# A change to a kernel

A Trainium2 kernel in Tile for eight cores. Each change is traced through the code before it is run; then its result is given, and at the end why.

## The inputs

From the reference program:

~~~python
D_MODEL = 1024
BATCH = 1
SEQ = 1024
DEPTH = 1
CHUNK = 64
N_META = 16
EPS = 1e-6
POOL_GROUPS = 4
POOL_WINDOWS = (2, 4, 8, 16)
POOL_WIDTH = D_MODEL // 4
POOL_GDIM = POOL_WIDTH // POOL_GROUPS
CONV_WIDTH = D_MODEL // 4
CONV_KSIZE = 31
FOX_HEADS = 8
FOX_HEAD_DIM = 64
FOX_WIDTH = FOX_HEADS * FOX_HEAD_DIM
Q_BLOCK = 128
N_BRANCH = 3
IN_SPLITS = (POOL_WIDTH, CONV_WIDTH, CONV_WIDTH, FOX_WIDTH, FOX_WIDTH, FOX_WIDTH, FOX_HEADS, N_BRANCH * D_MODEL)
N_IN = sum(IN_SPLITS)
N_GROUPS = 4
EXPERTS_PER_GROUP = 4
N_EXPERTS = N_GROUPS * EXPERTS_PER_GROUP
TOP_K = 2
EXPERT_HIDDEN = D_MODEL // 4
kernel_name = "hybrid_pool_conv_fox_hmoe_meta"
_drawn_inputs = setup_float32
def setup_float32(seed: int = 0) -> dict:
    key = jax.random.key(0)
    ks = jax.random.split(key, 32)
    f32 = jnp.float32
    nrm = lambda k, shape, s: (jax.random.normal(k, shape, f32) * s).astype(f32)
    D = D_MODEL
    return {
        "x": nrm(ks[0], (BATCH, SEQ, D), 1.0),
        "meta": nrm(ks[1], (N_META, D), 1.0),
        "norm1_g": 1.0 + nrm(ks[2], (DEPTH, D), 0.02),
        "w_in": nrm(ks[3], (DEPTH, D, N_IN), D ** -0.5),
        "b_forget": jax.random.uniform(ks[4], (DEPTH, FOX_HEADS), f32, 1.0, 6.0),
        "pool_w": nrm(ks[5], (DEPTH, POOL_GROUPS, POOL_GDIM, POOL_GDIM), POOL_GDIM ** -0.5),
        "pool_b": nrm(ks[6], (DEPTH, POOL_GROUPS, POOL_GDIM), 0.01),
        "pool_scale": 1.0 + nrm(ks[7], (DEPTH, POOL_WIDTH), 0.1),
        "conv_w": nrm(ks[8], (DEPTH, CONV_KSIZE, CONV_WIDTH), CONV_KSIZE ** -0.5),
        "conv_b": nrm(ks[9], (DEPTH, CONV_WIDTH), 0.01),
        "conv_ln_g": 1.0 + nrm(ks[10], (DEPTH, CONV_WIDTH), 0.02),
        "conv_ln_b": nrm(ks[11], (DEPTH, CONV_WIDTH), 0.01),
        "w_out_a": nrm(ks[12], (DEPTH, POOL_WIDTH, D), POOL_WIDTH ** -0.5),
        "w_out_b": nrm(ks[13], (DEPTH, CONV_WIDTH, D), CONV_WIDTH ** -0.5),
        "w_out_c": nrm(ks[14], (DEPTH, FOX_WIDTH, D), FOX_WIDTH ** -0.5),
        "w_o": nrm(ks[15], (DEPTH, D, D), D ** -0.5),
        "norm2_g": 1.0 + nrm(ks[16], (DEPTH, D), 0.02),
        "router_g": nrm(ks[17], (DEPTH, D, N_GROUPS), D ** -0.5),
        "router_g_b": nrm(ks[18], (DEPTH, N_GROUPS), 0.01),
        "router_e": nrm(ks[19], (DEPTH, D, N_EXPERTS), D ** -0.5),
        "router_e_b": nrm(ks[20], (DEPTH, N_EXPERTS), 0.01),
        "exp_w1": nrm(ks[21], (DEPTH, N_EXPERTS, D, EXPERT_HIDDEN), D ** -0.5),
        "exp_w3": nrm(ks[22], (DEPTH, N_EXPERTS, D, EXPERT_HIDDEN), D ** -0.5),
        "exp_w2": nrm(ks[23], (DEPTH, N_EXPERTS, EXPERT_HIDDEN, D), EXPERT_HIDDEN ** -0.5),
        "final_g": 1.0 + nrm(ks[24], (D,), 0.02),
    }
def setup_float32(seed=0):
    import zlib
    import numpy as np
    out = dict(_drawn_inputs(seed))
    spreads = {}
    factors = {'norm1_g': 2.754,
     'pool_b': 23.799,
     'conv_b': 5.543,
     'conv_ln_g': 16.46,
     'conv_ln_b': 32.451,
     'router_g_b': 20.557,
     'router_e_b': 43.311,
     'final_g': 8.083,
     'norm2_g': 6.217}
    for name, (base, spread) in spreads.items():
        noise = np.random.default_rng([zlib.crc32(name.encode()), seed]).standard_normal(out[name].shape)
        drawn = base * np.exp(spread * noise) if base else spread * noise
        out[name] = __import__('jax').numpy.asarray(drawn.astype(out[name].dtype))
    for name, factor in factors.items():
        out[name] = (out[name] * factor).astype(out[name].dtype)
    return out
def setup_inputs():
    return {k: jnp.asarray(v).astype(jnp.bfloat16) for k, v in setup_float32(0).items()}
~~~

## The kernel

This version passes the check below. Parts that the changes do not touch are left out, as marked.

~~~python
import numpy as np
import concourse.bass as bass
import concourse.tile as tile
from concourse import mybir
from concourse.libnrt import PhysicalAddress, get_dma_mask_from_physical, logical_to_physical_core_id
F32 = mybir.dt.float32
BF = mybir.dt.bfloat16
HF = mybir.dt.float16
ALU = mybir.AluOpType
ACT = mybir.ActivationFunctionType
AX = mybir.AxisListType
GROUPS = [list(range(8))]
EPS = 1e-6
CAP = 64
LIM = CAP
NEG = -1e30
def input_shard_spec():
    return {}
def kernel(tc, ins, outs):
    nc = tc.nc
    out = outs[0]
    from contextlib import ExitStack
    with ExitStack() as es:
        P = es.enter_context(tc.sbuf_pool(name="sb", bufs=1))
        PR = es.enter_context(tc.sbuf_pool(name="rot", bufs=2))
# ... lines 26 to 28 left out
        def T(shape, dt, name, tag=None):
            return P.tile(shape, dt, name=name, tag=tag or name)
        def A2(dt=F32):
            n = 1024 if dt == F32 else 2048
            return psA.tile([128, n], dt, name="pa", tag="pa")
        def B1(dt=F32):
            n = 512 if dt == F32 else 1024
            return psB.tile([128, n], dt, name="pb", tag="pb")
        def C1(dt=F32):
            n = 512 if dt == F32 else 1024
            return psC.tile([128, n], dt, name="pc", tag="pc")
        mm = nc.tensor.matmul
        V, S, G = nc.vector, nc.scalar, nc.gpsimd
# ... lines 42 to 44 left out
        id_f = T([128, 128], F32, "id_f")
        id_b = T([128, 128], BF, "id_b")
# ... lines 47 to 62 left out
        G.affine_select(out=id_f[:], in_=ones_f[:], pattern=[[-1, 128]], compare_op=ALU.is_equal, fill=0.0, base=0, channel_multiplier=1)
        V.tensor_copy(id_b[:], id_f[:])
        V.tensor_copy(id_h[:], id_f[:])
        SYNC = mybir.DependencyInfo(mybir.DependencyClass.Sync, mybir.DependencyReason.DATA)
        chain = []
        def load(dst, src, depth=2):
            d = nc.sync.dma_start(out=dst, in_=src)
            if len(chain) >= depth:
                tc.add_manual_dep(d.ins, chain[-depth].ins.name, SYNC, reason="paced loads")
            chain.append(d)
            return d
        x_all = T([128, 8, 1024], BF, "x_all", "w_o")
        x_own = T([128, 1024], BF, "x_own")
        x_hal = T([32, 1024], BF, "x_hal")
        x_meta = T([16, 1024], BF, "x_meta")
        hm_src = T([32, 1024], BF, "hm_src")
        hmask = T([32, 2], F32, "hmask")
# ... lines 80 to 92 left out
        S.dma_start(out=stage1[:], in_=ins["norm1_g"][0].rearrange("(c p) -> c p", p=128))
        S.dma_start(out=x_meta[:], in_=ins["meta"][:, :])
        for q in range(3):
            nc.sync.dma_start(out=w_own[:, :, q * 64:(q + 1) * 64], in_=wi[:, :, bass.ds(pid * 64 + 768 + q * 512, 64)])
        with nc.allow_non_contiguous_dma(reason="one forget column"):
# ... lines 98 to 124 left out
        load(w_oa, ins["w_out_a"][0].rearrange("(k p) n -> p k n", p=128))
        load(w_ob, ins["w_out_b"][0].rearrange("(k p) n -> p k n", p=128))
        load(w_oc[:], ins["w_out_c"][0].rearrange("(k p) n -> p k n", p=128))
        wov = ins["w_o"][0].rearrange("(k p) n -> p k n", p=128)
        load(w_o[:, 0:4], wov[:, 0:4])
        load(w_o[:, 4:8], wov[:, 4:8])
        load(g2bc[:], ins["norm2_g"][0].partition_broadcast(128))
        e13 = T([128, 2, 2, 8, 256], BF, "e13", "w_g0")
        e1, e3 = e13[:, 0], e13[:, 1]
        e2 = T([128, 2, 2, 1024], BF, "e2", "w_oab")
        for e in range(2):
            load(e1[:, e], ins["exp_w1"][0, bass.ds(pid + 8 * e, 1)].rearrange("a (k p) n -> p (a k) n", p=128))
            load(e3[:, e], ins["exp_w3"][0, bass.ds(pid + 8 * e, 1)].rearrange("a (k p) n -> p (a k) n", p=128))
        for e in range(2):
            load(e2[:, e], ins["exp_w2"][0, bass.ds(pid + 8 * e, 1)].rearrange("a (k p) n -> p (a k) n", p=128))
        fgbc = T([128, 1024], BF, "fgbc", "wos")
        load(fgbc[:], ins["final_g"][:].partition_broadcast(128))
        G.affine_select(out=tri[:], in_=ones_f[:], pattern=[[1, 128]], compare_op=ALU.is_ge, fill=0.0, base=0, channel_multiplier=-1)
        G.affine_select(out=cmask[:], in_=cmask[:], pattern=[[-1, 128]], compare_op=ALU.is_ge, fill=NEG, base=0, channel_multiplier=1)
        G.affine_select(out=cmaskT[:], in_=cmaskT[:], pattern=[[1, 128]], compare_op=ALU.is_ge, fill=NEG, base=0, channel_multiplier=-1)
        G.iota(iota[:], pattern=[[1, CAP]], base=128, channel_multiplier=0, allow_small_or_imprecise_dtypes=True)
        V.tensor_tensor(out=stri[:], in0=tri[:], in1=id_f[:], op=ALU.subtract)
        pwarm = A2()
        for i in range(6):
            mm(pwarm[:, 0:128], id_f[:], id_f[:], start=True, stop=True, skip_group_check=True)
        def warm(n):
            for _ in range(n):
                mm(pwarm[:, 512:1024], id_b[:], id_b[:].unsqueeze(1).to_broadcast([128, 4, 128]), start=True, stop=True, skip_group_check=True)
        def rsqrt(dst, src, n, scale, w=1):
            t = P.tile([128, w], F32, name="rs_t%d" % rsqrt.k)
            rsqrt.k += 1
            V.tensor_scalar(out=t[0:n], in0=src, scalar1=scale, scalar2=EPS, op0=ALU.mult, op1=ALU.add)
            G.tensor_tensor(out=dst, in0=t[0:n], in1=mhalf[0:n, 0:w], op=ALU.pow)
        rsqrt.k = 0
        vecT = T([128, 128], F32, "vecT")
        pv = B1(BF)
        nc.tensor.transpose(pv[:, 0:8], stage1[:], id_b[0:8, 0:8])
        g1T = T([128, 8], F32, "g1T")
        V.tensor_copy(g1T[:], pv[:, 0:8])
        def vec(nme, i):
            if nme == "norm1_g":
                return g1T[:, i:i + 1]
            k = rows[nme] + i
            return vecT[:, k:k + 1]
        wq = T([128, 8, 194], HF, "wq")
        wl = T([128, 8, 128], HF, "wl")
        wt32 = T([128, 8, 193], F32, "wt32", "t1")
        g1b = g1T[:].unsqueeze(2)
        xT = T([128, 8, 1040], BF, "xT")
        junk = T([128, 1024], BF, "junk")
        junk2 = T([128, 1024], BF, "junk2")
        ss = T([128, 12], F32, "ss")
        V.memset(ss[:, 8:9], 1.0)
        rstd_a = T([128, 9], F32, "rstd_a")
        qT = T([97, 1024], HF, "qT")
        kT = T([97, 1040], HF, "kT")
        V.memset(qT[64:96, :], 8.0)
        V.memset(kT[64:96, :], 0.0)
        V.memset(kT[96:97, :], 8.0)
        vt = T([128, 9, 66], HF, "vt")
        V.memset(vt[:, :, 64:66], 1.0)
        rep = T([128, 1040], F32, "rep")
# ... lines 187 to 192 left out
        def xpose(s):
            px = C1(BF) if s % 2 else B1(BF)
            pxv = px[:].rearrange("p (k t) -> p k t", k=8)
            for k in range(8):
                nc.tensor.transpose(pxv[:, k, :], x_all[:, s, k * 128:(k + 1) * 128], id_b[:])
            V.tensor_copy(xT[:, :, s * 128:(s + 1) * 128], pxv)
        def square(s, e):
            if e is S:
                S.activation(junk[:], x_all[:, s, :], ACT.Square, accum_out=ss[:, s:s + 1])
            else:
                e.scalar_tensor_tensor(out=junk2[:], in0=x_all[:, s, :], scalar=1.0, in1=x_all[:, s, :], op0=ALU.mult, op1=ALU.mult,
                                       accum_out=ss[:, s:s + 1])
        pqks = {}
        reps = {}
        def qk_mm(h, c0, c1, i_):
            n = c1 - c0
            if i_ == 0:
                pqks[h] = A2()
            for k in range(8):
                mm(pqks[h][:, 0:n], (wq, wl)[i_][:, k, 0:128], xT[:, k, c0:c1], start=(i_ == 0 and k == 0), stop=(i_ == 1 and k == 7))
        rstd_b = T([128, 9, 2], BF, "rstd_b")
        def rstd_pair(a, b):
            V.tensor_copy(rstd_b[:, a:b, 0], rstd_a[:, a:b])
            V.tensor_tensor(out=rstd_b[:, a:b, 1], in0=rstd_a[:, a:b], in1=rstd_b[:, a:b, 0], op=ALU.subtract)
        def rep_mm(h, c0, c1):
            prep_ = C1()
            for s in range(c0 // 128, (c1 + 127) // 128):
                n = min(128, c1 - s * 128)
                for i in range(2):
                    mm(prep_[:, s * 128 - c0:s * 128 - c0 + n], rstd_b[0:n, s, i:i + 1].to_broadcast([n, 128]), id_b[0:n, 0:n], start=(i == 0),
                       stop=(i == 1), skip_group_check=True)
            S.copy(rep[:, c0:c1], prep_[:, 0:c1 - c0])
        def qk_out(h, c0, c1):
            n = c1 - c0
            V.tensor_tensor(out=kT[0:64, c0:c1], in0=pqks[h][64:128, 0:n], in1=rep[64:128, c0:c1], op=ALU.mult)
            if h < 2:
                V.tensor_tensor(out=qT[0:64, c0:c1], in0=pqks[h][0:64, 0:n], in1=rep[0:64, c0:c1], op=ALU.mult)
        pvs = {}
        def vproj(t0, t1_):
            pvs[t0] = B1()
            for s in range(t0, t1_):
                n = 128 if s < 8 else 16
                for k in range(8):
                    mm(pvs[t0][0:n, (s - t0) * 66:(s - t0) * 66 + 66], xT[:, k, s * 128:s * 128 + n], wq[:, k, 128:194], start=(k == 0), stop=(k == 7),
                       skip_group_check=True)
        def vout(t0, t1_):
            pv3 = pvs[t0][:, 0:330].rearrange("p (a b) -> p a b", a=5)
            parts = [(128, t0, min(t1_, 8))] + ([(16, 8, 9)] if t1_ == 9 else [])
            for n, a_, b_ in parts:
                rb_ = rstd_a[0:n, a_:b_].unsqueeze(2)
                V.tensor_tensor(out=zt[0:n, a_:b_, :], in0=pv3[0:n, a_ - t0:b_ - t0, 64:66], in1=rb_.to_broadcast([n, b_ - a_, 2]), op=ALU.mult)
            c = slice(t0, t1_)
            V.scalar_tensor_tensor(out=z[:, c], in0=zt[:, c, 0], scalar=bfo[:], in1=zt[:, c, 1], op0=ALU.add, op1=ALU.add)
            V.tensor_scalar(out=zm[:, c], in0=z[:, c], scalar1=0.0, scalar2=None, op0=ALU.min)
            V.scalar_tensor_tensor(out=za[:, c], in0=zm[:, c], scalar=2.0, in1=z[:, c], op0=ALU.mult, op1=ALU.subtract)
            vout.last = G.tensor_tensor(out=za[:, c], in0=ebase[:, c], in1=za[:, c], op=ALU.pow)
            S.activation(za[:, c], za[:, c], ACT.Ln, bias=1.0)
        def vcopy(t0, t1_):
            pv3 = pvs[t0][:, 0:330].rearrange("p (a b) -> p a b", a=5)
            for n, a_, b_ in [(128, t0, min(t1_, 8))] + ([(16, 8, 9)] if t1_ == 9 else []):
                rb_ = rstd_a[0:n, a_:b_].unsqueeze(2)
                V.tensor_tensor(out=vt[0:n, a_:b_, 0:64], in0=pv3[0:n, a_ - t0:b_ - t0, 0:64], in1=rb_.to_broadcast([n, b_ - a_, 64]), op=ALU.mult)
        uh = T([128, 8, 160], HF, "uh")
        ul = T([128, 8, 160], HF, "ul")
        rstd = T([128, 1], F32, "rstd")
        rstd_h = T([32, 1], F32, "rstd_h")
        scn = T([128, 8], F32, "scn")
        F9 = T([128, 9], F32, "F9")
        F27 = T([128, 9, 2], HF, "F27")
        ET = mybir.EngineType
        tmp_h = T([128, 8, 160], F32, "tmp_h", "th")
        hal, hal2 = x_hal, hm_src
        xTo = T([128, 8, 128], BF, "xTo")
        rbs = T([128, 160], F32, "rbs", "dif")
        with tc.manual_schedule(engines={ET.PE, ET.Activation, ET.DVE, ET.Pool}):
            V.tensor_tensor(out=wt32[:], in0=w_own[:, :, 0:193], in1=g1b.to_broadcast([128, 8, 193]), op=ALU.mult)
            S.copy(wq[:, :, 0:193], wt32[:])
            warm(10)
            xpose(0)
            xpose(1)
            square(0, S)
            square(1, S)
            V.tensor_tensor(out=wq[:, :, 193:194], in0=wt32[:, :, 192:193], in1=wq[:, :, 192:193], op=ALU.subtract)
            G.tensor_tensor(out=wl[:], in0=wt32[:, :, 0:128], in1=wq[:, :, 0:128], op=ALU.subtract)
            warm(2)
            xpose(2)
            xpose(3)
            square(2, S)
            square(3, V)
            pxo = C1(BF)
            for k in range(8):
                nc.tensor.transpose(pxo[:, k * 128:(k + 1) * 128], x_own[:, k * 128:(k + 1) * 128], id_b[:])
            V.tensor_tensor(out=tmp_h[:, :, 32:160], in0=pxo[:].rearrange("p (k t) -> p k t", k=8), in1=g1b.to_broadcast([128, 8, 128]), op=ALU.mult)
            V.tensor_copy(xTo[:], pxo[:].rearrange("p (k t) -> p k t", k=8))
            qk_mm(0, 0, 512, 0)
            rsqrt(rstd_a[:, 0:4], ss[:, 0:4], 128, 1.0 / 1024, 4)
            xpose(4)
            xpose(5)
# ... lines 291 to 293 left out
            xpose(7)
            px2 = C1(BF)
            px2v = px2[:, 0:128].rearrange("p (k t) -> p k t", k=8)
            for k in range(8):
                nc.tensor.transpose(px2v[:, k, :], x_meta[:, k * 128:(k + 1) * 128], id_b[0:16, 0:16])
            V.tensor_copy(xT[:, :, 1024:1040], px2v)
            S.activation(junk[0:16], x_meta[:], ACT.Square, accum_out=ss[0:16, 8:9])
            square(7, S)
            rstd_pair(0, 4)
            vproj(0, 4)
            vproj(4, 9)
            vout(0, 4)
            square(6, V)
            rsqrt(rstd_a[:, 4:9], ss[:, 4:9], 128, 1.0 / 1024, 5)
            qk_mm(0, 0, 512, 1)
            rep_mm(0, 0, 512)
            vcopy(0, 4)
            rstd_pair(4, 9)
            rep_mm(1, 512, 1024)
            rep_mm(2, 1024, 1040)
            vout(4, 9)
            qk_out(0, 0, 512)
            vcopy(4, 9)
            qk_mm(1, 512, 1024, 0)
            V.tensor_tensor(out=lf[:], in0=zm[:], in1=za[:], op=ALU.subtract)
            V.tensor_tensor_scan(out=scn[:], data0=ones_f[:, 0:8], data1=lf[:, 0:8], initial=0.0, op0=ALU.mult, op1=ALU.add)
            V.tensor_scalar(out=hal2[:], in0=hm_src[:], scalar1=hmask[:, 1:2], scalar2=None, op0=ALU.mult)
            V.scalar_tensor_tensor(out=hal[:], in0=x_hal[:], scalar=hmask[:, 0:1], in1=hal2[:], op0=ALU.mult, op1=ALU.add)
            pF = B1()
            mm(pF[:, 0:9], tri[:], lf[:], start=True, stop=False, skip_group_check=True)
            mm(pF[:, 0:8], ones_f[0:16, :], lf[0:16, 8:9].to_broadcast([16, 8]), start=False, stop=False, skip_group_check=True)
            mm(pF[:, 1:8], ones_f[:], scn[:, 0:7], start=False, stop=True, skip_group_check=True)
            V.tensor_scalar(out=F9[:], in0=pF[:, 0:9], scalar1=-1.0, scalar2=60000.0, op0=ALU.mult, op1=ALU.min)
            V.tensor_copy(F27[:, :, 0], F9[:])
            V.tensor_tensor(out=F27[:, :, 1], in0=F9[:], in1=F27[:, :, 0], op=ALU.subtract)
            S.activation(lnw[:], za[:, 8:9], ACT.Exp)
            S.activation(junk[0:32], hal[:], ACT.Square, accum_out=ss[0:32, 10:11])
            S.activation(junk[:], x_own[:], ACT.Square, accum_out=ss[:, 9:10])
            qk_mm(1, 512, 1024, 1)
            qk_mm(2, 1024, 1040, 0)
            qk_mm(2, 1024, 1040, 1)
            pN = B1(HF)
            for s in range(8):
                nc.tensor.transpose(pN[0:2, s * 128:s * 128 + 128], F27[:, s, :], id_h[:])
            pN2 = B1(HF)
            nc.tensor.transpose(pN2[0:2, 0:16], F27[0:16, 8, :], id_h[0:16, 0:16])
            V.tensor_tensor(out=kT[0:64, 1024:1040], in0=pqks[2][64:128, 0:16], in1=rep[64:128, 1024:1040], op=ALU.mult)
            V.tensor_tensor(out=kT[0:64, 512:1024], in0=pqks[1][64:128, 0:512], in1=rep[64:128, 512:1024], op=ALU.mult)
            S.copy(kT[64:66, 0:512], pN[0:2, 0:512])
            S.copy(kT[64:66, 512:1024], pN[0:2, 512:1024])
            V.tensor_copy(kT[64:66, 1024:1040], pN2[0:2, 0:16])
            V.tensor_tensor(out=qT[0:64, 512:1024], in0=pqks[1][0:64, 0:512], in1=rep[0:64, 512:1024], op=ALU.mult)
            rsqrt(rstd_h[:], ss[0:32, 10:11], 32, 1.0 / 1024)
            rsqrt(rstd[:], ss[:, 9:10], 128, 1.0 / 1024)
            pxh = C1(BF)
            for k in range(8):
                nc.tensor.transpose(pxh[:, k * 32:(k + 1) * 32], hal[:, k * 128:(k + 1) * 128], id_b[0:32, 0:32])
        late = []
        for g in range(4):
            c, h = g // 2, g % 2
            late.append(lambda c=c, h=h, g=g: G.dma_start(out=pw[h * 64:h * 64 + 64, c, h * 64:h * 64 + 64], in_=ins["pool_w"][0, g]))
        late.append(lambda: G.dma_start(out=rb_g[:, 0:4], in_=ins["router_g_b"][0].partition_broadcast(128)))
        late.append(lambda: G.dma_start(out=rb_g[:, 4:20], in_=ins["router_e_b"][0].partition_broadcast(128)))
        oS = T([128, 8, 104], HF, "oS")
        gw32 = T([128, 8, 20], F32, "gw32")
        gwr = T([128, 8, 40], HF, "gwr")
        wosT = T([128, 8, 128], BF, "wosT", "junk2")
        lw = T([128, 80], F32, "lw")
        worf = T([128, 20], F32, "worf")
# ... lines 363 to 366 left out
        nm16 = T([128, 8], HF, "nm16")
        oR = T([128, 8, 104], HF, "oR")
        den = T([128, 8, 1], F32, "den")
        ab = T([128, 2, 160], F32, "ab")
        th = T([128, 2, 160], F32, "th2")
        glu = T([128, 2, 160], F32, "glu")
        pab = {}
        def ab_mm(ch, i_):
            if i_ == 0:
                pab[ch] = B1() if ch == 4 else C1()
            for k in range(8):
                mm(pab[ch][:, 0:160], w_ab[:, k, ch * 128:(ch + 1) * 128], (uh, ul)[i_][:, k, :], start=(i_ == 0 and k == 0), stop=(i_ == 1 and k == 7))
        def abproj(ch):
            ab_mm(ch, 0)
            ab_mm(ch, 1)
            return pab[ch]
        def meta_scores(half):
            i0 = half * 4
            pSm = B1()
            for i in range(i0, i0 + 4):
                mm(pSm[:, (i - i0) * 16:(i - i0) * 16 + 16], qT[0:96, i * 128:(i + 1) * 128], kT[0:96, 1024:1040], start=True, stop=True,
                   skip_group_check=True)
            V.reduce_max(mxm[:, i0:i0 + 4], pSm[:, 0:64].rearrange("p (a b) -> p a b", a=4), axis=AX.X)
        def scores(i, pS, o):
            W = 128 * (i + 1)
            for a in range(0, W, 512):
                b = min(W, a + 512)
                mm(pS[:, o + a:o + b], qT[0:96, i * 128:(i + 1) * 128], kT[0:96, a:b], start=True, stop=(b < W), skip_group_check=True)
                if b == W:
                    mm(pS[:, o + W - 128:o + W], id_b[:], cmask[:], start=False, stop=True, skip_group_check=True)
        def rowmax(i, pS, o):
            V.reduce_max(mxs[:, i:i + 1], pS[:, o:o + 128 * (i + 1)], axis=AX.X)
        def negmax(half):
            i0 = half * 4
            V.tensor_tensor(out=mxs[:, i0:i0 + 4], in0=mxs[:, i0:i0 + 4], in1=mxm[:, i0:i0 + 4], op=ALU.max)
            V.tensor_scalar(out=nm16[:, i0:i0 + 4], in0=mxs[:, i0:i0 + 4], scalar1=-0.125, scalar2=None, op0=ALU.mult)
        def maxrow(half):
            i0 = half * 4
            pM = B1(HF)
            for i in range(4):
                nc.tensor.transpose(pM[0:1, i * 128:(i + 1) * 128], nm16[:, i0 + i:i0 + i + 1], id_h[:])
            S.copy(qT[96:97, i0 * 128:i0 * 128 + 512], pM[0:1, 0:512])
        pos = {}
        def probs(half, js, pST, pe_, eo):
            i0 = half * 4
            off = 0
            n = 16 if js[0] == 8 else 128
            for j in js:
                qa = max(i0, j) if j < 8 else i0
                Q = (i0 + 4 - qa) * 128
                mm(pST[0:n, off:off + Q], kT[:, j * 128:j * 128 + n], qT[:, qa * 128:(i0 + 4) * 128], start=True, stop=(j < i0 or j == 8),
                   skip_group_check=True)
                if i0 <= j < 8:
                    mm(pST[:, off:off + 128], id_b[:], cmaskT[:], start=False, stop=True, skip_group_check=True)
                pos[half, j] = (n, qa, pe_, eo + off)
                off += Q
            S.activation(pe_[0:n, eo:eo + off], pST[0:n, 0:off], ACT.Exp, scale=0.125)
        pof = {}
        def weigh(half):
            i0 = half * 4
            po = pof[half] = B1()
            for i in range(i0, i0 + 4):
                lst = [8] + list(range(i + 1))
                for m_, j in enumerate(lst):
                    n, qa, pe_, off = pos[half, j]
                    c_ = off + (i - qa) * 128
                    mm(po[:, (i - i0) * 65:(i - i0) * 65 + 65], pe_[0:n, c_:c_ + 128], vt[0:n, j, 0:65],
                       start=(m_ == 0), stop=(m_ == len(lst) - 1), skip_group_check=True)
        def outs_(half):
            i0 = half * 4
            pov = pof[half][:, 0:260].rearrange("p (a b) -> p a b", a=4)
            V.reciprocal(den[:, i0:i0 + 4, :], pov[:, :, 64:65])
            V.tensor_tensor(out=oS[:, i0:i0 + 4, 0:64], in0=pov[:, :, 0:64], in1=den[:, i0:i0 + 4, :].to_broadcast([128, 4, 64]), op=ALU.mult)
        def pet(j0, half):
            return T([128, 1024], HF, "pe%d_%d" % (j0, half), "pe%d" % j0)
        with tc.manual_schedule(engines={ET.PE, ET.Activation, ET.DVE}):
            meta_scores(0)
            pA, pB = A2(), A2()
            scores(0, pA, 0)
            scores(1, pA, 128)
            scores(2, pA, 512)
            scores(3, pB, 0)
            pr_bc = C1()
            mm(pr_bc[:, 0:32], rstd_h[:].to_broadcast([32, 128]), id_f[0:32, 0:32], start=True, stop=True, skip_group_check=True)
            mm(pr_bc[:, 32:160], rstd[:].to_broadcast([128, 128]), id_f[:], start=True, stop=True, skip_group_check=True)
            S.copy(rbs[:], pr_bc[:, 0:160])
            V.tensor_tensor(out=tmp_h[:, :, 0:32], in0=pxh[:, 0:256].rearrange("p (k t) -> p k t", k=8), in1=g1b.to_broadcast([128, 8, 32]), op=ALU.mult)
            pow_last = G.tensor_tensor(out=tmp_h[:], in0=tmp_h[:], in1=rbs[:].unsqueeze(1).to_broadcast([128, 8, 160]), op=ALU.mult)
            rows = {}
            r = 0
            for nme, cnt in (("norm2_g", 8), ("pool_b", 2), ("pool_scale", 2),
                             ("conv_b", 2), ("conv_ln_g", 2), ("conv_ln_b", 2), ("conv_w", 62)):
                rows[nme] = r
                if nme == "pool_b":
                    src = ins[nme][0].rearrange("a b -> (a b)").rearrange("(c p) -> c p", p=128)
                elif nme == "conv_w":
                    src = ins[nme][0].rearrange("k (c p) -> (k c) p", p=128)
                else:
                    src = ins[nme][0].rearrange("(c p) -> c p", p=128)
                d = G.dma_start(out=stage[r:r + cnt, :], in_=src)
                tc.add_manual_dep(d.ins, pow_last.ins.name, SYNC, reason="late small loads")
                r += cnt
            rowmax(0, pA, 0)
            rowmax(1, pA, 128)
            rowmax(2, pA, 512)
            rowmax(3, pB, 0)
            negmax(0)
            pwo = C1(BF)
            for k in range(8):
                nc.tensor.transpose(pwo[:, k * 128:(k + 1) * 128], wos[:, k * 128:(k + 1) * 128], id_b[:])
            S.copy(wosT[:], pwo[:].rearrange("p (k t) -> p k t", k=8))
            p4 = A2()
            scores(4, p4, 0)
            rowmax(4, p4, 0)
            maxrow(0)
            p5 = A2()
            scores(5, p5, 0)
            rowmax(5, p5, 0)
            e0 = pet(0, 0)
            probs(0, (0,), C1(), e0, 0)
            probs(0, (1, 3), C1(), e0, 512)
            p6 = A2()
            scores(6, p6, 0)
            rowmax(6, p6, 0)
            probs(0, (2,), B1(), pet(2, 0), 0)
            probs(0, (8,), C1(), pet(8, 0), 0)
            S.copy(uh[:], tmp_h[:])
            ul_op = G.tensor_tensor(out=ul[:], in0=tmp_h[:], in1=uh[:], op=ALU.subtract)
            meta_scores(1)
            p7 = A2()
            scores(7, p7, 0)
            rowmax(7, p7, 0)
            negmax(1)
            weigh(0)
            ab_mm(5, 0)
            maxrow(1)
            outs_(0)
            ab_mm(3, 0)
            probs(1, (0, 1), A2(), pet(0, 1), 0)
            probs(1, (2, 3), A2(), pet(2, 1), 0)
            ab_mm(4, 0)
            probs(1, (4, 5), A2(), pet(4, 1), 0)
            ab_mm(5, 1)
            S.activation(th[:, 1, :], pab[5][:, 0:160], ACT.Tanh, scale=0.5)
            probs(1, (6, 7), A2(), pet(6, 1), 0)
            ab_mm(3, 1)
            V.scalar_tensor_tensor(out=glu[:, 1, :], in0=th[:, 1, :], scalar=1.0, in1=pab[3][:, 0:160], op0=ALU.add, op1=ALU.mult)
            ab_mm(4, 1)
            S.activation(th[:, 0, :], pab[4][:, 0:160], ACT.Tanh, scale=0.5)
            probs(1, (8,), B1(), pet(8, 1), 0)
            pv2_ = C1(BF)
            nc.tensor.transpose(pv2_[:, 0:128], stage[:], id_b[:])
            V.tensor_copy(vecT[:], pv2_[:, 0:128])
            V.tensor_tensor(out=gw32[:], in0=w_r[:], in1=vecT[:, 0:8].unsqueeze(2).to_broadcast([128, 8, 20]), op=ALU.mult)
            V.tensor_copy(gwr[:, :, 0:20], gw32[:])
            V.tensor_tensor(out=gwr[:, :, 20:40], in0=gw32[:], in1=gwr[:, :, 0:20], op=ALU.subtract)
            abproj(2)
            V.scalar_tensor_tensor(out=glu[:, 0, :], in0=th[:, 0, :], scalar=1.0, in1=pab[2][:, 0:160], op0=ALU.add, op1=ALU.mult)
            weigh(1)
            plw = C1()
            for k in range(8):
                mm(plw[:, 0:40], wosT[:, k, :], gwr[:, k, :], start=(k == 0), stop=(k == 7), skip_group_check=True)
            for k in range(8):
                mm(plw[:, 40:80], xTo[:, k, :], gwr[:, k, :], start=(k == 0), stop=(k == 7), skip_group_check=True)
            V.tensor_copy(lw[:], plw[:, 0:80])
            V.tensor_tensor(out=worf[:], in0=lw[:, 0:20], in1=lw[:, 20:40], op=ALU.add)
            V.tensor_copy(worp[:, 0:20], worf[:])
            V.tensor_tensor(out=worp[:, 20:40], in0=worf[:], in1=worp[:, 0:20], op=ALU.subtract)
            outs_(1)
        V.tensor_tensor(out=lgx[:], in0=lw[:, 40:60], in1=lw[:, 60:80], op=ALU.add)
        for f_ in late:
            tc.add_manual_dep(f_().ins, ul_op.ins.name, SYNC, reason="late small loads")
        G.tensor_copy(oS[:, :, 64:104], worp[:].unsqueeze(1).to_broadcast([128, 8, 40]))
        def exchange(dst, src, pat, kind, n=1):
            with tc.collective(replica_groups=GROUPS, shared_outs=[dst], sems=1) as cc:
                (recv,) = cc.sems
                inc = cc.remote_dma_broadcast_einops(dst, src, remote_sem=recv, **{kind: pat})
                cc.wait_inc(recv, inc, acquire=[dst])
        exchange(oR[:], oS[:], "R p S f -> S p R f", "rearrange")
        with tc.manual_schedule(engines={ET.PE}):
            for c in range(2):
                pa_ = abproj(c)
                S.copy(ab[:, c, :], pa_[:, 0:160])
            cacc = T([128, 2, 128], F32, "cacc")
            cac2 = T([128, 2, 128], F32, "cac2")
            hv = T([128, 6], F32, "hv")
            for n_, (nme, f_) in enumerate((("conv_b", 2.0), ("conv_ln_g", 0.25), ("conv_ln_b", 0.5))):
                V.tensor_scalar(out=hv[:, 2 * n_:2 * n_ + 2], in0=vecT[:, rows[nme]:rows[nme] + 2], scalar1=f_, scalar2=None, op0=ALU.mult)
            NP = 25
            prod = T([128, NP, 128], F32, "prod", "xT")
            for k in range(NP):
                S.activation(prod[:, k, :], glu[:, 1, 33 - NP + k:161 - NP + k], ACT.Copy, scale=vec("conv_w", (31 - NP + k) * 2 + 1))
                if k % 5 == 4 and k > 5:
                    G.tensor_tensor(out=prod[:, 0:5, :], in0=prod[:, 0:5, :], in1=prod[:, k - 4:k + 1, :], op=ALU.add)
# ... lines 561 to 563 left out
            for c, n_k in ((1, 31 - NP), (0, 31)):
                V.tensor_scalar(out=cacc[:, c, :], in0=glu[:, c, 2:130], scalar1=vec("conv_w", c), scalar2=hv[:, c:c + 1], op0=ALU.mult, op1=ALU.add)
                V.tensor_scalar(out=cac2[:, c, :], in0=glu[:, c, 3:131], scalar1=vec("conv_w", 2 + c), scalar2=None, op0=ALU.mult)
                for k in range(2, n_k):
                    acc = (cac2 if k % 2 else cacc)[:, c, :]
                    V.scalar_tensor_tensor(out=acc, in0=glu[:, c, 2 + k:130 + k], scalar=vec("conv_w", k * 2 + c), in1=acc, op0=ALU.mult, op1=ALU.add)
                V.tensor_tensor(out=cacc[:, c, :], in0=cacc[:, c, :], in1=cac2[:, c, :], op=ALU.add)
            V.tensor_tensor(out=cacc[:, 1, :], in0=cacc[:, 1, :], in1=prod[:, 0, :], op=ALU.add)
            def split(name, src, shape, fast=False):
                h = T(shape, HF, name + "_h")
                l = T(shape, HF, name + "_l")
                if fast:
                    S.copy(h[:], src)
                    V.tensor_tensor(out=l[:], in0=src, in1=h[:], op=ALU.subtract)
                else:
                    G.tensor_copy(h[:], src)
                    G.tensor_tensor(out=l[:], in0=src, in1=h[:], op=ALU.subtract)
                return h, l
            s2 = T([128, 2, 160], F32, "s2")
            s4 = T([128, 2, 160], F32, "s4")
            s8 = T([128, 160], F32, "s8")
            s16 = T([128, 160], F32, "s16")
            G.tensor_tensor(out=s2[:, :, 1:160], in0=ab[:, 0:2, 1:160], in1=ab[:, 0:2, 0:159], op=ALU.add)
            G.tensor_tensor(out=s4[:, :, 3:160], in0=s2[:, :, 3:160], in1=s2[:, :, 1:158], op=ALU.add)
            G.tensor_tensor(out=s8[:, 7:160], in0=s4[:, 1, 7:160], in1=s4[:, 1, 3:156], op=ALU.add)
            G.tensor_tensor(out=s16[:, 15:160], in0=s8[:, 15:160], in1=s8[:, 7:152], op=ALU.add)
            dif = T([128, 2, 128], F32, "dif")
            for pr0, c, st, wd in ((0, 0, s2[0:64, 0, 32:160], 2), (64, 0, s4[64:128, 0, 32:160], 4),
                                   (0, 1, s8[0:64, 32:160], 8), (64, 1, s16[64:128, 32:160], 16)):
                V.scalar_tensor_tensor(out=dif[pr0:pr0 + 64, c, :], in0=st, scalar=1.0 / wd, in1=ab[pr0:pr0 + 64, c, 32:160],
                                       op0=ALU.mult, op1=ALU.subtract)
            dh, dl = split("dif", dif[:], [128, 2, 128])
            gt = T([128, 3, 8, 128], F32, "gt", "w_ab")
            def gates(b, hf):
                pg = C1()
                for ct in range(4):
                    ch = hf * 4 + ct
                    for k in range(8):
                        mm(pg[:, ct * 128:(ct + 1) * 128], w_g[b][:, k, ch * 128:(ch + 1) * 128], uh[:, k, 32:160], start=(k == 0), stop=(k == 7),
                           skip_group_check=True)
                S.activation(gt[:, b, hf * 4:hf * 4 + 4, :].rearrange("p a b -> p (a b)"), pg[:], ACT.Tanh, scale=0.5)
# ... lines 605 to 662 left out
        R = T([128, 128], F32, "rt")
# ... lines 664 to 680 left out
        ohf = oneh[:].rearrange("p e s -> p (e s)")
        def keep_warm(src, n):
            pz = A2()
            for _ in range(n):
                mm(pz[:, 0:512], id_b[:], src, start=True, stop=True, skip_group_check=True)
        def mean_eps(acc, n):
            V.tensor_scalar(out=acc[:, n:n + 1], in0=acc[:, 0:1], scalar1=1.0 / 1024, scalar2=EPS, op0=ALU.mult, op1=ALU.add)
            for i in range(1, n):
                yield
                V.scalar_tensor_tensor(out=acc[:, n:n + 1], in0=acc[:, i:i + 1], scalar=1.0 / 1024, in1=acc[:, n:n + 1], op0=ALU.mult, op1=ALU.add)
            yield
        with tc.manual_schedule(engines={ET.PE, ET.Activation, ET.DVE, ET.Pool}):
# ... lines 693 to 762 left out
            def one_hot(h):
                es_ = slice(h * 8, h * 8 + 8)
                V.tensor_tensor(out=oneh[:, es_, :], in0=iota[:].unsqueeze(1).to_broadcast([128, 8, CAP]),
                                in1=posm[:, es_].unsqueeze(2).to_broadcast([128, 8, CAP]), op=ALU.is_equal)
# ... lines 767 to 795 left out
            keep_warm(disp[:, 2, :, 0:64], 2)
        def exchange(dst, src, pat):
            n = len(dst)
            with tc.collective(replica_groups=GROUPS, shared_outs=dst, sems=n) as cc:
                incs = [cc.remote_dma_broadcast_einops(dst[i], src[i], remote_sem=cc.sems[i], rearrange=pat) for i in range(n)]
                for i in range(n):
                    cc.wait_inc(cc.sems[i], incs[i], acquire=[dst[i]])
        exchange([mrv[:, i] for i in range(4)], [disp[:, i] for i in range(4)], "R p S f -> S p R f")
        n_max = nc.values_load(cnt[0:1, 16:17], min_val=0, max_val=128)
        with tc.If(n_max > LIM):
# ... lines 806 to 817 left out
            with tc.For_i(0, 16) as e:
                n_e = nc.values_load(cnt[0:1, bass.ds(e, 1)], min_val=0, max_val=128)
                with tc.If(n_e > LIM):
# ... lines 821 to 824 left out
                    for m in range(2):
# ... lines 826 to 829 left out
                        sl_ = PR.tile([128, 512], F32, name="silu_o", tag="silu")
# ... lines 831 to 839 left out
        for e in range(2):
            for m in range(2):
# ... lines 842 to 845 left out
                sl_ = PR.tile([128, 512], F32, name="silu", tag="silu")
# ... lines 847 to 884 left out
        G.tensor_tensor(out=rstd3[:], in0=ss3[:, 4:5], in1=mhalf[0:128, 0:1], op=ALU.pow)
        of = T([128, 1024], BF, "of", "x_hal")
        S.activation(of[:, 0:384], h3g[:, 0:384], ACT.Copy, scale=rstd3[:])
        V.tensor_scalar(out=of[:, 384:1024], in0=h3g[:, 384:1024], scalar1=rstd3[:], scalar2=None, op0=ALU.mult)
# ... lines 889 to 906 left out
~~~

## The check

Each version is built for the chip and then run in the instruction-level simulator with its race detector on. The run must end, and the outputs must be finite and agree with the reference within bounds. A version can fail by a data race, a semaphore race, a deadlock, NaN or inf, wrong values, a read of memory that it has not written, or a refusal by the build. The simulator fills memory that was never written with NaN and refuses most reads of bytes that still belong to an earlier tile. Tile gives a tile its slot at its first write; tiles of one tag take their slots in the order in which the code first writes them, while other ready work may be reordered; a deadlock over slots is found when the kernel is built.

## Change 1, to the kernel above

~~~diff
--- before.py
+++ after.py
@@ -254,16 +254,16 @@
                 V.tensor_tensor(out=vt[0:n, a_:b_, 0:64], in0=pv3[0:n, a_ - t0:b_ - t0, 0:64], in1=rb_.to_broadcast([n, b_ - a_, 64]), op=ALU.mult)
         uh = T([128, 8, 160], HF, "uh")
         ul = T([128, 8, 160], HF, "ul")
-        rstd = T([128, 1], F32, "rstd")
-        rstd_h = T([32, 1], F32, "rstd_h")
+        rstd2c = T([128, 2], F32, "rstd2c")
+        rstd, rstd_h = rstd2c[:, 0:1], rstd2c[0:32, 1:2]
+        ssh = T([32, 2], F32, "ssh")
+        dmask = T([32, 2, 32], BF, "dmask")
         scn = T([128, 8], F32, "scn")
         F9 = T([128, 9], F32, "F9")
         F27 = T([128, 9, 2], HF, "F27")
         ET = mybir.EngineType
         tmp_h = T([128, 8, 160], F32, "tmp_h", "th")
-        hal, hal2 = x_hal, hm_src
         xTo = T([128, 8, 128], BF, "xTo")
-        rbs = T([128, 160], F32, "rbs", "dif")
         with tc.manual_schedule(engines={ET.PE, ET.Activation, ET.DVE, ET.Pool}):
             V.tensor_tensor(out=wt32[:], in0=w_own[:, :, 0:193], in1=g1b.to_broadcast([128, 8, 193]), op=ALU.mult)
             S.copy(wq[:, :, 0:193], wt32[:])
@@ -302,12 +302,20 @@
             rstd_pair(0, 4)
             vproj(0, 4)
             vproj(4, 9)
+            for i in range(2):
+                V.tensor_scalar(out=dmask[:, i, :], in0=id_b[0:32, 0:32], scalar1=hmask[:, i:i + 1], scalar2=None, op0=ALU.mult)
+            S.activation(junk[:], x_own[:], ACT.Square, accum_out=ss[:, 9:10])
+            S.activation(junk[0:32], x_hal[:], ACT.Square, accum_out=ssh[:, 0:1])
             vout(0, 4)
+            S.activation(junk[0:32], hm_src[:], ACT.Square, accum_out=ssh[:, 1:2])
             square(6, V)
             rsqrt(rstd_a[:, 4:9], ss[:, 4:9], 128, 1.0 / 1024, 5)
             qk_mm(0, 0, 512, 1)
             rep_mm(0, 0, 512)
             vcopy(0, 4)
+            V.tensor_tensor(out=ssh[:], in0=ssh[:], in1=hmask[:], op=ALU.mult)
+            V.tensor_tensor(out=ss[0:32, 10:11], in0=ssh[:, 0:1], in1=ssh[:, 1:2], op=ALU.add)
+            rsqrt(rstd2c[:], ss[:, 9:11], 128, 1.0 / 1024, 2)
             rstd_pair(4, 9)
             rep_mm(1, 512, 1024)
             rep_mm(2, 1024, 1040)
@@ -317,8 +325,15 @@
             qk_mm(1, 512, 1024, 0)
             V.tensor_tensor(out=lf[:], in0=zm[:], in1=za[:], op=ALU.subtract)
             V.tensor_tensor_scan(out=scn[:], data0=ones_f[:, 0:8], data1=lf[:, 0:8], initial=0.0, op0=ALU.mult, op1=ALU.add)
-            V.tensor_scalar(out=hal2[:], in0=hm_src[:], scalar1=hmask[:, 1:2], scalar2=None, op0=ALU.mult)
-            V.scalar_tensor_tensor(out=hal[:], in0=x_hal[:], scalar=hmask[:, 0:1], in1=hal2[:], op0=ALU.mult, op1=ALU.add)
+            pxh = C1()
+            for k in range(8):
+                for i, src in enumerate((x_hal, hm_src)):
+                    mm(pxh[:, k * 32:(k + 1) * 32], src[:, k * 128:(k + 1) * 128], dmask[:, i, :], start=(i == 0), stop=(i == 1), skip_group_check=True)
+            pr_bc = C1()
+            mm(pr_bc[:, 0:32], rstd_h.to_broadcast([32, 128]), id_f[0:32, 0:32], start=True, stop=True, skip_group_check=True)
+            mm(pr_bc[:, 32:160], rstd.to_broadcast([128, 128]), id_f[:], start=True, stop=True, skip_group_check=True)
+            V.tensor_tensor(out=tmp_h[:, :, 0:32], in0=pxh[:, 0:256].rearrange("p (k t) -> p k t", k=8), in1=g1b.to_broadcast([128, 8, 32]), op=ALU.mult)
+            V.tensor_tensor(out=tmp_h[:], in0=tmp_h[:], in1=pr_bc[:, 0:160].unsqueeze(1).to_broadcast([128, 8, 160]), op=ALU.mult)
             pF = B1()
             mm(pF[:, 0:9], tri[:], lf[:], start=True, stop=False, skip_group_check=True)
             mm(pF[:, 0:8], ones_f[0:16, :], lf[0:16, 8:9].to_broadcast([16, 8]), start=False, stop=False, skip_group_check=True)
@@ -327,8 +342,8 @@
             V.tensor_copy(F27[:, :, 0], F9[:])
             V.tensor_tensor(out=F27[:, :, 1], in0=F9[:], in1=F27[:, :, 0], op=ALU.subtract)
             S.activation(lnw[:], za[:, 8:9], ACT.Exp)
-            S.activation(junk[0:32], hal[:], ACT.Square, accum_out=ss[0:32, 10:11])
-            S.activation(junk[:], x_own[:], ACT.Square, accum_out=ss[:, 9:10])
+            S.copy(uh[:], tmp_h[:])
+            ul_op = G.tensor_tensor(out=ul[:], in0=tmp_h[:], in1=uh[:], op=ALU.subtract)
             qk_mm(1, 512, 1024, 1)
             qk_mm(2, 1024, 1040, 0)
             qk_mm(2, 1024, 1040, 1)
@@ -343,11 +358,6 @@
             S.copy(kT[64:66, 512:1024], pN[0:2, 512:1024])
             V.tensor_copy(kT[64:66, 1024:1040], pN2[0:2, 0:16])
             V.tensor_tensor(out=qT[0:64, 512:1024], in0=pqks[1][0:64, 0:512], in1=rep[0:64, 512:1024], op=ALU.mult)
-            rsqrt(rstd_h[:], ss[0:32, 10:11], 32, 1.0 / 1024)
-            rsqrt(rstd[:], ss[:, 9:10], 128, 1.0 / 1024)
-            pxh = C1(BF)
-            for k in range(8):
-                nc.tensor.transpose(pxh[:, k * 32:(k + 1) * 32], hal[:, k * 128:(k + 1) * 128], id_b[0:32, 0:32])
         late = []
         for g in range(4):
             c, h = g // 2, g % 2
@@ -373,7 +383,7 @@
         pab = {}
         def ab_mm(ch, i_):
             if i_ == 0:
-                pab[ch] = B1() if ch == 4 else C1()
+                pab[ch] = C1()
             for k in range(8):
                 mm(pab[ch][:, 0:160], w_ab[:, k, ch * 128:(ch + 1) * 128], (uh, ul)[i_][:, k, :], start=(i_ == 0 and k == 0), stop=(i_ == 1 and k == 7))
         def abproj(ch):
@@ -446,12 +456,6 @@
             scores(1, pA, 128)
             scores(2, pA, 512)
             scores(3, pB, 0)
-            pr_bc = C1()
-            mm(pr_bc[:, 0:32], rstd_h[:].to_broadcast([32, 128]), id_f[0:32, 0:32], start=True, stop=True, skip_group_check=True)
-            mm(pr_bc[:, 32:160], rstd[:].to_broadcast([128, 128]), id_f[:], start=True, stop=True, skip_group_check=True)
-            S.copy(rbs[:], pr_bc[:, 0:160])
-            V.tensor_tensor(out=tmp_h[:, :, 0:32], in0=pxh[:, 0:256].rearrange("p (k t) -> p k t", k=8), in1=g1b.to_broadcast([128, 8, 32]), op=ALU.mult)
-            pow_last = G.tensor_tensor(out=tmp_h[:], in0=tmp_h[:], in1=rbs[:].unsqueeze(1).to_broadcast([128, 8, 160]), op=ALU.mult)
             rows = {}
             r = 0
             for nme, cnt in (("norm2_g", 8), ("pool_b", 2), ("pool_scale", 2),
@@ -464,7 +468,7 @@
                 else:
                     src = ins[nme][0].rearrange("(c p) -> c p", p=128)
                 d = G.dma_start(out=stage[r:r + cnt, :], in_=src)
-                tc.add_manual_dep(d.ins, pow_last.ins.name, SYNC, reason="late small loads")
+                tc.add_manual_dep(d.ins, ul_op.ins.name, SYNC, reason="late small loads")
                 r += cnt
             rowmax(0, pA, 0)
             rowmax(1, pA, 128)
@@ -474,11 +478,13 @@
             pwo = C1(BF)
             for k in range(8):
                 nc.tensor.transpose(pwo[:, k * 128:(k + 1) * 128], wos[:, k * 128:(k + 1) * 128], id_b[:])
-            S.copy(wosT[:], pwo[:].rearrange("p (k t) -> p k t", k=8))
             p4 = A2()
             scores(4, p4, 0)
             rowmax(4, p4, 0)
             maxrow(0)
+            abproj(5)
+            S.copy(wosT[:], pwo[:].rearrange("p (k t) -> p k t", k=8))
+            S.activation(th[:, 1, :], pab[5][:, 0:160], ACT.Tanh, scale=0.5)
             p5 = A2()
             scores(5, p5, 0)
             rowmax(5, p5, 0)
@@ -489,39 +495,36 @@
             scores(6, p6, 0)
             rowmax(6, p6, 0)
             probs(0, (2,), B1(), pet(2, 0), 0)
+            abproj(3)
+            V.scalar_tensor_tensor(out=glu[:, 1, :], in0=th[:, 1, :], scalar=1.0, in1=pab[3][:, 0:160], op0=ALU.add, op1=ALU.mult)
             probs(0, (8,), C1(), pet(8, 0), 0)
-            S.copy(uh[:], tmp_h[:])
-            ul_op = G.tensor_tensor(out=ul[:], in0=tmp_h[:], in1=uh[:], op=ALU.subtract)
             meta_scores(1)
             p7 = A2()
             scores(7, p7, 0)
             rowmax(7, p7, 0)
             negmax(1)
             weigh(0)
-            ab_mm(5, 0)
+            abproj(4)
+            S.activation(th[:, 0, :], pab[4][:, 0:160], ACT.Tanh, scale=0.5)
             maxrow(1)
             outs_(0)
-            ab_mm(3, 0)
+            abproj(2)
+            V.scalar_tensor_tensor(out=glu[:, 0, :], in0=th[:, 0, :], scalar=1.0, in1=pab[2][:, 0:160], op0=ALU.add, op1=ALU.mult)
             probs(1, (0, 1), A2(), pet(0, 1), 0)
             probs(1, (2, 3), A2(), pet(2, 1), 0)
-            ab_mm(4, 0)
-            probs(1, (4, 5), A2(), pet(4, 1), 0)
-            ab_mm(5, 1)
-            S.activation(th[:, 1, :], pab[5][:, 0:160], ACT.Tanh, scale=0.5)
-            probs(1, (6, 7), A2(), pet(6, 1), 0)
-            ab_mm(3, 1)
-            V.scalar_tensor_tensor(out=glu[:, 1, :], in0=th[:, 1, :], scalar=1.0, in1=pab[3][:, 0:160], op0=ALU.add, op1=ALU.mult)
-            ab_mm(4, 1)
-            S.activation(th[:, 0, :], pab[4][:, 0:160], ACT.Tanh, scale=0.5)
-            probs(1, (8,), B1(), pet(8, 1), 0)
             pv2_ = C1(BF)
             nc.tensor.transpose(pv2_[:, 0:128], stage[:], id_b[:])
             V.tensor_copy(vecT[:], pv2_[:, 0:128])
             V.tensor_tensor(out=gw32[:], in0=w_r[:], in1=vecT[:, 0:8].unsqueeze(2).to_broadcast([128, 8, 20]), op=ALU.mult)
             V.tensor_copy(gwr[:, :, 0:20], gw32[:])
             V.tensor_tensor(out=gwr[:, :, 20:40], in0=gw32[:], in1=gwr[:, :, 0:20], op=ALU.subtract)
-            abproj(2)
-            V.scalar_tensor_tensor(out=glu[:, 0, :], in0=th[:, 0, :], scalar=1.0, in1=pab[2][:, 0:160], op0=ALU.add, op1=ALU.mult)
+            abproj(0)
+            S.copy(ab[:, 0, :], pab[0][:, 0:160])
+            probs(1, (4, 5), A2(), pet(4, 1), 0)
+            abproj(1)
+            probs(1, (6, 7), A2(), pet(6, 1), 0)
+            S.copy(ab[:, 1, :], pab[1][:, 0:160])
+            probs(1, (8,), B1(), pet(8, 1), 0)
             weigh(1)
             plw = C1()
             for k in range(8):
@@ -544,9 +547,6 @@
                 cc.wait_inc(recv, inc, acquire=[dst])
         exchange(oR[:], oS[:], "R p S f -> S p R f", "rearrange")
         with tc.manual_schedule(engines={ET.PE}):
-            for c in range(2):
-                pa_ = abproj(c)
-                S.copy(ab[:, c, :], pa_[:, 0:160])
             cacc = T([128, 2, 128], F32, "cacc")
             cac2 = T([128, 2, 128], F32, "cac2")
             hv = T([128, 6], F32, "hv")
~~~

### Trace

1. Hunks in the diff's order.
 - Tiles: `rstd2c` [128, 2] replaces `rstd` and `rstd_h`, which become views of column 0 on 128 partitions and column 1 on partitions 0-31. `ssh` [32, 2] and `dmask` [32, 2, 32] are new. `hal`, `hal2` and `rbs` go.
 - First block, early: two `dmask` writes and three Square activations into `ss[:, 9:10]`, `ssh[:, 0:1]` and `ssh[:, 1:2]`; then a mask multiply, an add into `ss[0:32, 10:11]` and `rsqrt(rstd2c[:], ss[:, 9:11], 128, 1.0 / 1024, 2)`.
 - First block, later: `pxh` becomes fp32 in `C1()`, filled by 16 matmuls; `pr_bc` moves here; `tmp_h`, `uh` and `ul` are finished here. The old halo blend, its squares, two `rsqrt` calls and eight transposes go.
 - `ab_mm` takes `C1()` for every channel.
 - Second block: old `pr_bc` code goes; small loads hang on `ul_op`; `abproj(5,3,4,2,0,1)` are placed among the scores and probs; the `ab` copies move in from the third block.

2. The halo blend. The old code formed `x_hal*hmask0 + hm_src*hmask1` and transposed it. The new code does `mm(pxh[:, k*32:(k+1)*32], src[:, k*128:(k+1)*128], dmask[:, i, :], ...)`. For k=0, i=0 the stationary operand is `x_hal[:, 0:128]` ([32, 128]) and the moving one is [32, 32], giving 128x32, started at i=0 and accumulated at i=1. For k=3 the columns are 96:128, for k=7 224:256. A diagonal matrix times the rows, transposed, is the old result. Both operands are bf16 in SBUF and the output is fp32 in one bank. Each group closes before the next opens, so a start that clears the bank's written-bits, as the Trainium skill's PSUM page describes, does not cut an open sum. `dmask` has both halves written by the `for i in range(2)` loop earlier on Vector. Closed by `stop=(i == 1)`.

3. Is the squared sum still equivalent? `ssh` holds the sums of squares of the two sources; it is multiplied by `hmask[:]`, [32, 2], and the columns are added. With a 0/1 mask choosing one source this equals the sum of squares of the blend. The lines that fill `hmask` are left out, so the mask's values are not settled here. Both `ssh` columns are written by Scalar before the Vector multiply in text, and Tile puts the wait between the engines.

4. The widened `rsqrt`. The call passes n=128, w=2 with `src = ss[:, 9:11]`. Inside, `V.tensor_scalar(out=t[0:n], in0=src, scalar1=scale, scalar2=EPS, ...)` therefore reads 128 partitions by 2 columns: `ss[0:128, 9]` and `ss[0:128, 10]`.
 Who writes them? Column 9: `S.activation(junk[:], x_own[:], ACT.Square, accum_out=ss[:, 9:10])`, all 128 partitions. Column 10: `V.tensor_tensor(out=ss[0:32, 10:11], ...)`, partitions 0-31 only.
 Question: who writes `ss[32:128, 10]`?

5. The printed writers of `ss` in order: `ss = T([128, 12], F32, "ss")`, then `V.memset(ss[:, 8:9], 1.0)`, which covers column 8 alone; `square(s, e)` into columns 0 to 7; `accum_out=ss[0:16, 8:9]` for the meta rows; column 9; `ss[0:32, 10:11]`. None reaches rows 32-127 of column 10. The column 8 memset shows the need: `rsqrt(rstd_a[:, 4:9], ss[:, 4:9], 128, ...)` reads rows 16-127 of column 8, which no sum fills. Before the change column 10 had no such need, since the old call was `rsqrt(rstd_h[:], ss[0:32, 10:11], 32, 1.0 / 1024)`, limited to 32 rows. The new call covers 96 further rows, one fp32 each, and the diff adds no memset for them. Lines 187-192 and 291-293 are left out and are stated to be untouched parts; they are not guessed at.

6. What follows? Rows 32-127 of `t[:, 1]` come from never-written bytes, which the simulator fills with NaN; `G.tensor_tensor(... op=ALU.pow)` carries them into `rstd2c[32:128, 1]`. Do these reach an output? `rstd_h = rstd2c[0:32, 1:2]` is read only on 32 rows by `rstd_h.to_broadcast([32, 128])`, and `rstd` is column 0. So the numerical result would not be spoiled; the offence is the read itself, at the Vector `tensor_scalar`, on every schedule.

7. Remaining: `pr_bc`. `mm(pr_bc[:, 0:32], rstd_h.to_broadcast([32, 128]), id_f[0:32, 0:32])` uses clean rows. The product `V.tensor_tensor(out=tmp_h[:], in0=tmp_h[:], in1=pr_bc[:, 0:160]...)` has one PSUM input, so the PSUM page's limit of one tensor input from PSUM is kept. The `tmp_h[:, :, 0:32]` write precedes it on Vector, and columns 32:160 come from `pxo` earlier. Legal.

8. Tag "pc" order in the new code: `pxh`, `pr_bc`, `pwo`, `pab[5]`, two probs tiles, `pab[3]`, probs (8,), `pab[4]`, `pab[2]`, `pv2_`, `pab[0]`, `pab[1]`, `plw`. The pool depth is left out; `pxh` and `pr_bc` live together in the text, and the old code too kept `pxh` open while `pr_bc` was first written. Taking two: `pab[5]` needs `pr_bc` free, which is the `tmp_h` multiply in the first block. The first probs tile needs `pwo` free: `S.copy(wosT[:], ...)` stands before the Exp on Scalar and waits on transposes already issued. The second needs Tanh of `pab[5]`, also earlier. In the middle, `pab[4]` needs `pab[3]` read by the `glu[:, 1, :]` line, which precedes it in text. At the end, `pab[1]` needs `pv2_` copied, `plw` needs `pab[0]` copied: both earlier. No cycle is seen.

9. Tag "pb": `pab[4]` left it, which only lessens its load. `probs(1, (8,), B1(), ...)` comes after `outs_(0)`, which ends `pof[0]`.

10. Small loads: `stage` DMAs depend on `ul_op`, which now stands in the first block before them, and it needs `uh` and `tmp_h` only; no loop back from `vecT`. The name `ul_op` is bound before both uses. `ab` is allocated before the second block and its copies precede the pooling adds. `glu[:, 1]` follows `th[:, 1]`, written by the Tanh just before `p5`. These hold.

11. Weighing: the matmul blend, the moved projections and the slot order hold as printed. The one failure is the read of `ss[32:128, 10]` by the two-column `rsqrt`; it occurs in the first block on every schedule, ahead of any output. It would be reported as a read of unwritten memory; a NaN report is the second possibility, since the same bytes hold NaN. The forecast is a failure by reading memory that was never written.

Verdict before the run: it reads memory that it has not written, or goes out of bounds (chance of passing: 6 in 100).

### Result

The version read memory that it had not written, or went out of bounds.

~~~text
concourse.bass_interp.WorkerFailure: Worker process crashed during simulation: 1 (exit code 1), 2 (exit code 1), 3 (exit code 1), 4 (exit code 1), 5 (exit code 1), 6 (exit code 1), 7 (exit code 1), 8 (exit code 1)
Worker 1 raised RuntimeError: Attempt to read data for sbuf tensor ss_226 (id: 51) accessed memory that's partially uninitialized
(The other workers' errors are in this exception's `raised`, and on stderr.)
~~~

## Trying a fix

Steps 4 to 6 of the trace found this fault. The message's `ss_226` is `ss`, partially uninitialized because `rsqrt(rstd2c[:], ss[:, 9:11], 128, ...)` reads rows 32-127 of column 10. A repair can give those rows a value before `ss[0:32, 10:11]` is written; a memset beside column 8's does.

~~~diff
--- before.py
+++ after.py
@@ -176,4 +176,5 @@
         ss = T([128, 12], F32, "ss")
         V.memset(ss[:, 8:9], 1.0)
+        V.memset(ss[:, 10:11], 1.0)
         rstd_a = T([128, 9], F32, "rstd_a")
         qT = T([97, 1024], HF, "qT")
~~~

The memset writes all 128 rows of column 10, and the later add replaces rows 0-31, so the two-column `rsqrt` reads only written bytes and the 96 spare rows yield finite values that nothing uses. No tile, slot or space is added. The remaining risk is a fault hidden so far: the slot order of tag "pc", the written-bits of `pxh`, or the left-out values of `hmask`. None shows in the printed code, so passing is likely. Chance of passing: 85 in 100.

The patched version passed the check.

The run confirms that column 10 of `ss` was the only fault that the check met; the patched version was not run on a chip. The patch cures the fault, adds one small Vector write and gives up no part of the change. The cause's "before `ss[0:32, 10:11]` is written" binds only a memset of the whole column.

## Why change 1 failed

The rule comes from the check: a Vector read of memory never written, as here, fails, whether or not the result is used. In the kernel before the change `rsqrt(rstd_h[:], ss[0:32, 10:11], 32, 1.0 / 1024)` kept to the 32 written rows. On a chip the stale values would go through a multiply-add and a pow into unread elements; the code shows only the checker objecting.

The trace in hindsight. The forecast was right. Step 6 rightly kept the bad rows out of the outputs. Steps 4 and 5 hold. Step 5 left lines 187-192 and 291-293 unseen; the message, together with the one-line repair, settles that nothing there fills all of those rows before the read. Step 3 left the values of `hmask` open, and step 8 assumed two slots for "pc", whose depth is not printed; the pass of the patched version settles for the simulator that neither breaks the check.

To carry over. When two narrow calls are merged into one that reads a wider slice, list the writers of every partition and column of the new slice; under this check, for a Vector read as here, rows that no later line uses must either be written before the read or be kept out of it.
